# A change to a kernel

A Trainium2 kernel in raw Bass. Each change is traced through the code before it is run; then its result is given, and at the end why.

## The inputs

From the reference program:

~~~python
D_MODEL = 2048
BATCH = 1
SEQ = 256
DEPTH = 2
DEC_BATCH = 8
DEC_SEQ = 1
PAST_LEN = 2048
PAGE_SIZE = 128
N_EVEN = (DEPTH + 1) // 2
N_ODD = DEPTH // 2
MIX_W = D_MODEL
GLA_HEADS = 4
GLA_W = MIX_W // 2
GLA_DV = GLA_W // GLA_HEADS
GLA_KEY_W = GLA_W // 2
GLA_DK = GLA_KEY_W // GLA_HEADS
GLA_GATE_RANK = 16
GLA_GATE_TEMP = 16.0
POOL_W = MIX_W - GLA_W
POOL_WINDOWS = (2, 4, 8, 16)
POOL_GROUPS = len(POOL_WINDOWS)
POOL_GC = POOL_W // POOL_GROUPS
POOL_PAST = max(POOL_WINDOWS) - 1
EVEN_IN = 2 * GLA_KEY_W + 2 * GLA_W + GLA_GATE_RANK + POOL_W
HGRN_W = MIX_W // 2
HGRN_DK = 128
HGRN_HEADS = HGRN_W // HGRN_DK
HGRN_DV = HGRN_W // HGRN_HEADS
CONF_W = MIX_W - HGRN_W
CONV_W = 31
CONV_PAST = CONV_W - 1
ODD_IN = 4 * HGRN_W + 2 * CONF_W
D_FF = 4 * D_MODEL
LA_CHUNK = 64
EPS = 1e-6
MIN_GATE = 1e-30
kernel_name = 'hybrid_gla_pool_hgrn2_conformer_decode_step'
~~~

The reference program's inputs, by name, type and shape:

~~~text
x_prompt: float32 [1, 256, 2048]
x_sample: float32 [8, 1, 2048]
c_prompt: float32 [1, 2048]
c_sample: float32 [8, 2048]
state_gla: float32 [1, 8, 4, 128, 256]
state_pool: float32 [1, 8, 15, 1024]
state_hgrn: float32 [1, 8, 8, 128, 128]
state_conv: float32 [1, 8, 30, 1024]
w_ada: float32 [2, 2048, 12288]
b_ada: float32 [2, 12288]
norm_mix: float32 [2, 2048]
norm_mlp: float32 [2, 2048]
norm_final: float32 [2048]
ev_w_in: float32 [1, 2048, 4112]
ev_w_gate_up: float32 [1, 16, 512]
ev_b_gate: float32 [1, 512]
ev_gla_norm: float32 [1, 256]
ev_pool_w: float32 [1, 4, 256, 256]
ev_pool_scale: float32 [1, 1024]
ev_w_out: float32 [1, 2048, 2048]
od_w_in: float32 [1, 2048, 6144]
od_lb_raw: float32 [1, 1024]
od_hgrn_norm: float32 [1, 128]
od_conv_w: float32 [1, 31, 1024]
od_conv_b: float32 [1, 1024]
od_ln_g: float32 [1, 1024]
od_ln_b: float32 [1, 1024]
od_w_out: float32 [1, 2048, 2048]
mlp_w_up: float32 [2, 2048, 8192]
mlp_w_down: float32 [2, 8192, 2048]
~~~

## The kernel

This version passes the check below. Parts that the changes do not touch are left out, as marked.

~~~python
from contextlib import ExitStack
import numpy as np
import concourse.bass as bass
from concourse import mybir
F32 = mybir.dt.float32
F32R = mybir.dt.float32r
I32 = mybir.dt.int32
U8 = mybir.dt.uint8
ALU = mybir.AluOpType
ACT = mybir.ActivationFunctionType
AX = mybir.AxisListType
P = 128
D = 2048
KT = D // P
TP = 256
NS = 8
T = TP + NS
NC = NS + 1
GC = 256
MT = GC // P
# ... lines 21 to 26 left out
HG = 4
DK = 128
# ... lines 29 to 39 left out
VB = {"ev_b_gate": 0, "ev_gla_norm": 4, "ev_pool_scale": 6, "od_lb_raw": 14, "od_hgrn_norm": 22,
# ... lines 41 to 45 left out
G0 = {name: sum(n for _, n in GROUPS[:i]) for i, (name, _) in enumerate(GROUPS)}
ADA_IN0, ADA_OUT0, ADA_MLP0, ADA_ALL = 16, 32, 40, 96
def constants():
# ... lines 49 to 54 left out
    for g, w in enumerate(WINDOWS):
        inv[:, g, :] = 1.0 / np.minimum(np.arange(16) + 1, w).astype(np.float32)
    return {"ident": np.eye(P, dtype=np.float32), "masks": masks.reshape(CH, LEVELS * CH),
# ... lines 58 to 62 left out
CP = 32
OPAIRS = [0, 4, 6, 8]
VTURNS = [0, 6, 10, 14]
def idle(n):
    for _ in range(n):
        yield
# ... lines 69 to 74 left out
def build(nc, io, out):
    stack = ExitStack()
    with stack:
        used = [(nc.sbuf_base + 31) // 32 * 32]
        def at(name, shape, dt, offset):
            return nc.alloc_sbuf_tensor_at(name, shape, dt, offset=offset)
        def sb(name, shape, dt=F32):
            size = int(np.prod(shape[1:])) * (1 if dt == U8 else 4)
            offset = used[0]
            used[0] += (size + 31) // 32 * 32
            assert used[0] <= nc.sbuf_top, (name, used[0], nc.sbuf_top)
            return at(name, shape, dt, offset)
# ... lines 87 to 91 left out
        def sem(name):
            return stack.enter_context(nc.semaphore(name))
        x = sb("x", [P, KT, T])
# ... lines 95 to 97 left out
        w_hi = sb("w_hi", [P, NU, UW], F32R)
        o_araw = arena(KT * GC * 4)
        araw = at("araw", [P, 2, KT // 2, GC], F32, o_araw)
        mod = sb("mod", [P, 2, 96, NC])
        amod = sb("amod", [P, KT, NC])
        c_pad = sb("c_pad", [P, KT, CP])
        mod_rows = sb("mod_rows", [P, GC])
        mod_sum = sb("mod_sum", [P, MT, NC])
        bada = sb("bada", [P, 2, 96])
        va = sb("va", [P, 80])
        vb = sb("vb", [P, VB_ROWS])
        ident = sb("ident", [P, P])
        ones = sb("ones", [P, P])
        zero = sb("zero", [P, 1])
        masks = sb("masks", [P, LEVELS, CH], U8)
        inv_count = sb("inv_count", [P, len(WINDOWS), 16])
        lb = sb("lb", [P, 8])
# ... lines 115 to 120 stand in the diff
        pb = at("pb", [P, 2, TP], F32, o_rs)
        o_hid = arena(MT * T * 4)
        hid = at("hid", [P, MT, T], F32, o_hid)
        pa = at("pa", [P, 2, TP], F32, o_hid)
        g8 = sb("g8", [P, MT, NS])
        t8 = sb("t8", [P, KT, NS])
        wsum = sb("wsum", [P, MT, NS])
        decay8 = sb("decay8", [P, HG, NS])
        logp = sb("logp", [P, HG, T])
        o_sq = arena(2 * MT * T * 4)
        sq = at("sq", [P, 2, MT, T], F32, o_sq)
        hs = at("hs", [P, 4, TP], F32, o_sq)
# ... lines 133 to 146 left out
        gl = at("gl", [P, HG, T], F32, o_sq)
# ... lines 148 to 165 left out
        a_hi = at("a_hi", [P, AW], F32R, o_sq)
        a_lo = at("a_lo", [P, AW], F32R, o_sq + AW * 4)
        a_lr = at("a_lr", [16, T], F32, o_sq + 2 * AW * 4)
        o_tail = arena(4096)
        tail = at("tail", [CONV_TAIL, 1024], F32, o_tail)
        o_dec = [o_z + 16 * T * 4, o_araw]
        o_fac = [o_z + 32 * T * 4, o_araw + 8192]
        o_vT = [o_z + 40 * T * 4, o_mw + 4096]
        def pair(name, shape, offsets):
            return [at(f"{name}{layer}", shape, F32, offsets[layer]) for layer in range(2)]
# ... lines 176 to 188 stand in the diff
        pm = stack.enter_context(nc.psum_tensor("pm", [P, 4, 512], F32))
        raw_in = [[sem(f"raw_in{p}{h}") for h in range(2)] for p in range(2)]
        hi_ready = sem("hi_ready")
        lo_ready = sem("lo_ready")
        split_used = sem("split_used")
# ... lines 194 to 203 left out
        ident_in = sem("ident_in")
# ... lines 205 to 255 left out
        vtr_ready = sem("vtr_ready")
        dec8_ready = sem("dec8_ready")
        kmask_ready = sem("kmask_ready")
        kv_psum = sem("kv_psum")
        st_in = [sem(f"st_in{i}") for i in range(4)]
        st_ready = sem("st_ready")
# ... lines 262 to 267 stand in the diff
        dif_ready = sem("dif_ready")
        exp_ready = sem("exp_ready")
        fac_ready = sem("fac_ready")
        right_ready = sem("right_ready")
        end_ready = sem("end_ready")
# ... lines 273 to 277 left out
        s2_ready = sem("s2_ready")
        o_psum = sem("o_psum")
# ... lines 280 to 295 left out
        cv_done = sem("cv_done")
        lb_exp = sem("lb_exp")
        y_ready = sem("y_ready")
        y_psum = sem("y_psum")
# ... lines 300 to 318 stand in the diff
            n = HG * HEADS[q]["dv"]
            at_ = (b % HEADS[q]["bufs"]) * n
            return sts[HEADS[q]["layer"]][:, at_ // 1024, at_ % 1024:at_ % 1024 + n]
        def transfers(q, b):
            i = b % HEADS[q]["bufs"]
            before = sum(len(range(i, NS, HEADS[r]["bufs"])) for r in range(q) if i < HEADS[r]["bufs"])
            return before + b // HEADS[q]["bufs"] + 1
# ... lines 326 to 331 left out
        def _(sp):
# ... lines 333 to 357 left out
            sp.dma_start(ident[:, :], io["ident"]).then_inc(ident_in, 16)
# ... lines 359 to 383 left out
            def mlp_layer(l):
                def chunk(f, rates):
                    g = G0[f"up{l}_0"] + CHUNK_GROUPS * f
                    for b in range(2):
# ... lines 388 to 392 left out
                        elif isinstance(f, int) and n < 0:
# ... lines 394 to 418 left out
        def _(pool):
# ... lines 420 to 423 left out
            for name, row in VA.items():
                src = io[name]
                n = 16 if name == "norm_final" else 32
                src = src.rearrange("(k p) -> k p", p=P) if name == "norm_final" else src.rearrange("l (k p) -> (l k) p", p=P)
                pool.dma_start(va_rows[row:row + n, :], src).then_inc(const_in, 16)
            for name, row in VB.items():
                src = io[name].rearrange("l (k p) -> (l k) p", p=P)
                pool.dma_start(vb_rows[row:row + src.shape[0], :], src).then_inc(const_in, 16)
# ... lines 432 to 438 left out
            def scales(r):
# ... lines 440 to 442 left out
                for k in range(1, KT, 2):
                    if k >= 5:
                        pool.wait_ge(h_ready, KT * r + k - 3)
                    step(nc.gpsimd.tensor_tensor(hs[:, k % 4, :], x[:, k, 0:TP], rstd[:, 0:TP], ALU.mult))
                    nc.gpsimd.tensor_tensor(hs[:, k % 4, :], hs[:, k % 4, :], amod[:, k, 0:1].broadcast_to([P, TP]),
                                            ALU.mult).then_inc(hs_odd, 1)
            def states(q):
                h = HEADS[q]
                n = HG * h["dv"]
                nb = h["bufs"]
                if h["layer"] == 0:
                    src, dst, hsl = io["state_gla"][0], out["new_gla_sample"][0], slice(0, HG)
                else:
                    src, dst, hsl = io["state_hgrn"][0], out["new_hgrn_sample"][0], slice(h["q"], h["q"] + HG)
                def load(b):
                    pool.dma_start(state(q, b).rearrange("p (h v) -> p h v", h=HG),
                                   src[b, hsl].rearrange("h k v -> k h v")).then_inc(st_in[b % nb], 16)
                pool.wait_ge(o_psum, OPAIRS[q + 1])
                for b in range(nb):
                    load(b)
                for b in range(NS):
                    pool.wait_ge(st_ready, NS * q + b + 1)
                    pool.dma_start(dst[b, hsl].rearrange("h k v -> k h v"),
                                   state(q, b).rearrange("p (h v) -> p h v", h=HG)).then_inc(st_out[b % nb], 16)
# ... lines 467 to 470 left out
            def level_shares(q):
                zq = HEADS[q]["q"]
# ... lines 473 to 480 left out
                if q == 2:
                    pool.wait_ge(o8_psum, NS * q)
                    pool.wait_ge(small_out, 16 * (SMALL_OUTS - 1))
                    for b in range(NS - HEADS[1]["bufs"], NS):
                        pool.wait_ge(st_out[b % HEADS[1]["bufs"]], 16 * transfers(1, b))
                differ(0)
                for lv in range(LEVELS):
# ... lines 488 to 502 left out
                    nc.gpsimd.tensor_tensor(fr, qr, dr, ALU.mult).then_inc(right_ready, 1)
            def prompt_state(q):
                h = HEADS[q]
                name, hsl = ("new_gla_prompt", slice(0, HG)) if h["layer"] == 0 else ("new_hgrn_prompt", slice(h["q"], h["q"] + HG))
                pool.wait_ge(s2_ready, q + 1)
                pool.dma_start(out[name][0, 0, hsl].rearrange("h k v -> k h v"),
                               s2s[h["layer"]][:, 0:HG * h["dv"]].rearrange("p (h v) -> p h v", h=HG)).then_inc(small_out, 16)
# ... lines 510 to 525 left out
            for g, w in enumerate(WINDOWS):
                src, width, bufs = u[:, 2 * g:2 * g + 2, :], 1, [pa, pb]
                while width < w:
# ... lines 529 to 532 left out
                    src, width = dst, 2 * width
# ... lines 534 to 556 left out
        def _(pe):
# ... lines 558 to 605 left out
            def ada_group(a, banks):
# ... lines 607 to 611 left out
                for h in range(2):
                    if isinstance(a, int) and a < ADA_IN0:
                        i = 2 * a + h
                        pe.wait_ge(ada_first_in[i % 4], 16 * (i // 4 + 1))
                        src = araw_first[:, i % 4, :, :]
                    else:
                        pe.wait_ge(ada_in[h], 16 * (a - (ADA_IN0 - 1)))
                        src = araw[:, h, :, :]
# ... lines 620 to 625 left out
            def ada_turn(a, banks):
# ... lines 627 to 630 left out
                for m in range(MT):
                    last = turn(flipped[:, m * P:(m + 1) * P], mod_rows[:, m * P:(m + 1) * P], P)
                last.then_inc(turned, 1)
            def turn(dst, src, rows):
                return nc.tensor.transpose(dst, src, ident[0:rows, 0:rows])
            pe.wait_ge(ident_in, 16)
            pe.wait_ge(c_silu, 1)
            for k in range(KT):
                last = turn(pm[:, 1, k * NC:(k + 1) * NC], cs_rows[:, k * P:(k + 1) * P], NC)
# ... lines 640 to 644 left out
            turn(pm[:, 0, 0:80], va_rows[:, :], 80)
            turn(pm[:, 0, 80:80 + VB_ROWS], vb_rows[:, :], VB_ROWS)
            turn(pm[:, 0, 128:224], ba_rows[:, 0, :], 96)
            turn(pm[:, 0, 224:320], ba_rows[:, 1, :], 96).then_inc(tr_ready, 1)
# ... lines 649 to 659 left out
            for r in range(4):
                for k in range(4 * r, 4 * r + 4):
# ... lines 662 to 664 left out
                    for c in range(NCH):
                        turn(pm[:, b, c * P:(c + 1) * P], x_rows[:, c, k * P:(k + 1) * P], P)
                    turn(pm[:, b, TP:T], xs_rows[:, k * P:(k + 1) * P], NS).then_inc(tr_ready, 1)
# ... lines 668 to 679 left out
            def recurrence(q):
                hd = HEADS[q]
                nv, dv, zq, zk, zv = hd["nv"], hd["dv"], hd["q"], hd["k"], hd["v"]
                vt, fac, kdT, v8 = vTs[hd["layer"]], facs[hd["layer"]], kdTs[hd["layer"]], v8s[hd["layer"]]
                def turn_values(t):
                    if q == 0:
                        pe.wait_ge(evacuated, 4 + t + 1)
                    if t:
                        pe.wait_ge(vtr_ready, VTURNS[q] + t)
                    for c in range(NCH):
                        for m in range(2):
                            last = turn(pm[:, 2, (2 * c + m) * P:(2 * c + m + 1) * P],
                                        z[:, zv + 2 * t + m, c * CH:(c + 1) * CH], P)
                    last.then_inc(vtr_psum, 1)
                for i in range(SETS):
                    if i == 0:
# ... lines 696 to 699 left out
                        if q == 2:
                            pe.wait_ge(o8_taken, q)
                        pe.wait_ge(q_scaled, 1)
                        lhs = [[z[:, zk + h, c * CH:(c + 1) * CH] for h in range(HG)] for c in range(NCH)]
                        rhs = [[z[:, zq + h, c * CH:(c + 1) * CH] for h in range(HG)] for c in range(NCH)]
# ... lines 705 to 715 left out
                    if i in (2, 4, 6) and i // 2 <= nv // 2:
# ... lines 717 to 720 left out
                for c in range(NCH):
                    for h in range(HG):
                        last = turn(pm[:, c, h * P:(h + 1) * P], fac[:, 1, h, c * CH:(c + 1) * CH], P)
                last.then_inc(kd_psum, 1)
                yield
                if nv == 8:
# ... lines 727 to 729 left out
                pe.wait_ge(vtr_ready, VTURNS[q] + nv // 2)
                for h in range(HG):
                    o = h * dv
                    last = nc.tensor.matmul(in_banks(hd["sum_banks"], o, dv), kdT[:, 0, h * DK:(h + 1) * DK],
                                            vt[:, 0, o:o + dv], start=True, stop=True)
                last.then_inc(s1_psum, 1)
                yield
                for h in range(HG):
                    o = h * dv
                    if o == 512:
                        pe.wait_ge(s1_ready, q + 1)
                    last = nc.tensor.matmul(in_banks(hd["end_banks"], o, dv), kdT[:, 1, h * DK:(h + 1) * DK],
                                            vt[:, 1, o:o + dv], start=True, stop=True)
# ... lines 743 to 746 left out
                for jj in range(nv // 2):
                    if jj == 1:
                        pe.wait_ge(s2_ready, q + 1)
                    if jj == 3:
                        pe.wait_ge(o_ready, OPAIRS[q] + 1)
                    for m in range(2):
                        j = 2 * jj + m
                        h = j * P // dv
                        first, second = pm[:, hd["o_banks"][jj], m * TP:m * TP + CH], pm[:, hd["o_banks"][jj], m * TP + CH:(m + 1) * TP]
                        nc.tensor.matmul(first, vt[:, 0, j * P:(j + 1) * P], scores[:, 0, h, :], start=True, stop=True)
                        nc.tensor.matmul(second, vt[:, 1, j * P:(j + 1) * P], scores[:, 1, h, :], start=True, stop=False)
                        last = nc.tensor.matmul(second, s1[:, j * P:(j + 1) * P], fac[:, 0, h, 0:CH], start=False, stop=True)
                    last.then_inc(o_psum, 1)
# ... lines 760 to 792 stand in the diff
                pe.wait_ge(rstd_ready, 1)
                for k in range(KT):
                    cols = slice(16 * k, 16 * k + P)
                    nc.tensor.matmul(pm[:, 0, 0:T], a_hi[:, cols], h_hi[:, k, :], start=(k == 0), stop=False)
                    nc.tensor.matmul(pm[:, 0, 0:T], a_hi[:, cols], h_lo[:, k, :], start=False, stop=False)
# ... lines 798 to 802 left out
                for h in range(3):
                    last = nc.tensor.matmul(pm[:, (1, 2, 0)[h], 0:T], gate_up[:, h * DK:(h + 1) * DK], a_lr[:, :], start=True, stop=True)
                last.then_inc(gate_psum, 1)
                yield
                pe.wait_ge(gz_ready, 1)
                nc.tensor.matmul(pm[:, 1, 0:T], gate_up[:, 3 * DK:4 * DK], a_lr[:, :], start=True, stop=True).then_inc(gate_psum, 1)
                yield
# ... lines 810 to 820 stand in the diff
                for r in range(2):
                    if r:
                        pe.wait_ge(ors_ready, 1)
                    for i in range(2):
# ... lines 825 to 832 left out
                for j in range(8):
                    last = turn(pm[0:POOL_TAIL, 1 + j // 4, (j % 4) * P:(j % 4 + 1) * P], z[:, 24 + j, T - POOL_TAIL:T], P)
# ... lines 835 to 877 left out
            for j in range(8):
                last = turn(pm[:, 0, j * TAPS:(j + 1) * TAPS], cw_rows[:, j * P:(j + 1) * P], TAPS)
# ... lines 880 to 885 left out
            for j in range(8):
                last = turn(pm[0:CONV_TAIL, 2 + j // 4, (j % 4) * P:(j % 4 + 1) * P],
# ... lines 888 to 890 left out
            for j in range(8):
                if j >= 2:
                    pe.wait_ge(past_taken, j)
                for a in range(2):
                    last = turn(pm[:, j % 2, a * 120:(a + 1) * 120], pastc[:, a, j * P:(j + 1) * P], 120)
# ... lines 896 to 909 left out
            pe.wait_ge(o_ready, OPAIRS[3])
# ... lines 911 to 919 left out
            for r in range(3):
                for b in range(4):
# ... lines 922 to 926 left out
                    for m in range(4):
                        k = 4 * b + m
                        if r < 2:
                            last = turn(pm[:, b, m * P:(m + 1) * P], x[:, k, r * P:(r + 1) * P], P)
                        else:
                            last = turn(pm[0:NS, b, m * P:(m + 1) * P], x[:, k, TP:T], P)
                    last.then_inc(y_psum, 1)
        @block.scalar
        def _(act):
# ... lines 936 to 939 left out
            def hi(g, u, p):
# ... lines 941 to 944 left out
                nc.scalar.activation(w_hi[:, u, :], raw[:, p, u, :], ACT.Copy).then_inc(hi_ready, 1)
# ... lines 946 to 966 left out
            def rms(r, sums, tail_only=False):
                act.wait_ge(ss_done, sums)
                step(nc.scalar.activation(lnv[:, :], pm[:, 0, 0:T], ACT.Ln, bias=eps_t[:, :], scale=1.0 / D))
                nc.scalar.activation(rstd[:, :], lnv[:, :], ACT.Exp, scale=-0.5).then_inc(rstd_ready, 1)
            def modulate(r, l, sh):
                act.wait_ge(t8_ready, r + 1)
                nc.scalar.activation(h_hi[:, :, TP:T], t8[:, :, :], ACT.Copy).then_inc(h8_hi, 1)
# ... lines 974 to 982 left out
            nc.scalar.activation(c_pad[:, :, 0:NC], pm[:, 1, 0:KT * NC].rearrange("p (k n) -> p k n", n=NC),
                                 ACT.Copy).then_inc(tr_taken, 1)
# ... lines 985 to 997 left out
            nc.scalar.activation(a_hi[:, 0:KT * 16], a_w[:, :, :].rearrange("p k n -> p (k n)"), ACT.Copy).then_inc(aw_hi, 1)
            def decays(q, lv):
                dec = decs[HEADS[q]["layer"]]
# ... lines 1001 to 1014 left out
            def recurrence(q):
                hd = HEADS[q]
                nv, zv = hd["nv"], hd["v"]
                layer = hd["layer"]
                vt, dec, kdT, v8 = vTs[layer], decs[layer], kdTs[layer], v8s[layer]
                def take_values(t):
                    act.wait_ge(vtr_psum, VTURNS[q] + t + 1)
                    nc.scalar.activation(vt[:, :, 2 * t * P:(2 * t + 2) * P], pm[:, 2, :].rearrange("p (c n) -> p c n", c=NCH),
                                         ACT.Copy).then_inc(vtr_ready, 1)
                for lv in range(1, LEVELS + 1):
                    yield
                    i = lv - 1
                    if i in (2, 4, 6) and i // 2 <= nv // 2:
# ... lines 1028 to 1036 left out
                nc.scalar.activation(kdT[:, :, :], pm[:, 0:2, :], ACT.Copy).then_inc(kd_ready, 1)
                yield
                if nv == 8:
# ... lines 1040 to 1042 left out
                for i, b in enumerate(hd["sum_banks"]):
                    last = nc.scalar.activation(s1[:, 512 * i:512 * (i + 1)], pm[:, b, :], ACT.Copy)
# ... lines 1045 to 1047 left out
                for jj in range(nv // 2):
                    act.wait_ge(o_psum, OPAIRS[q] + jj + 1)
                    nc.scalar.activation(z[:, zv + 2 * jj:zv + 2 * jj + 2, 0:TP],
                                         pm[:, hd["o_banks"][jj], :].rearrange("p (m t) -> p m t", m=2), ACT.Copy).then_inc(o_ready, 1)
                    yield
                def mask_keys(b):
                    if b >= NS:
# ... lines 1055 to 1069 stand in the diff
                yield
                for b in range(NS + 1):
                    mask_keys(b + 2)
                    yield
            def mix_high(n, batches):
                for i, (dst, src) in enumerate(batches):
                    if i >= 2:
                        act.wait_ge(mix_f32, n + i - 1)
                    nc.scalar.activation(h_hi[:, dst:dst + 4, :], z[:, src:src + 4, :], ACT.Copy).then_inc(mix_hi, 1)
            def mixer0():
                yield from idle(7)
# ... lines 1081 to 1083 left out
                yield
                act.wait_ge(evacuated, 2)
                nc.scalar.activation(z[:, 0:4, :], z[:, 0:4, :], ACT.Copy, scale=float(DK) ** -0.5).then_inc(q_scaled, 1)
                yield
                decay_steps(0)
# ... lines 1089 to 1098 stand in the diff
                yield
                act.wait_ge(oss_psum, 2)
                nc.scalar.activation(logp[:, 2, :], pm[:, 2, 0:T], ACT.Ln, bias=eps_t[:, :], scale=1.0 / 256)
                step(nc.scalar.activation(logp[:, 3, :], pm[:, 0, 0:T], ACT.Ln, bias=eps_t[:, :], scale=1.0 / 256))
                act.wait_ge(ors_ready, 1)
                nc.scalar.activation(logp[:, :, :], logp[:, :, :], ACT.Exp, scale=-0.5).then_inc(ors_ready, 1)
# ... lines 1105 to 1107 left out
                nc.scalar.activation(tail[0:POOL_TAIL, :].rearrange("p (a n) -> p a n", a=2), pm[0:POOL_TAIL, 1:3, :],
                                     ACT.Copy).then_inc(tail_ready, 1)
                yield
                yield
                for g in range(4):
                    act.wait_ge(pool_psum, g + 1)
                    for e in range(2):
                        j = 2 * g + e
                        last = nc.scalar.activation(z[:, 40 + j, :], pm[:, e, 0:T], ACT.Copy,
                                                    scale=vb[:, VB["ev_pool_scale"] + j:VB["ev_pool_scale"] + j + 1])
# ... lines 1118 to 1121 left out
                nc.scalar.activation(h_hi[:, 0:4, :], z[:, 40:44, :], ACT.Copy).then_inc(mix_hi, 1)
# ... lines 1123 to 1126 left out
                nc.scalar.activation(h_hi[:, 4:8, :], z[:, 44:48, :], ACT.Copy).then_inc(mix_hi, 1)
# ... lines 1128 to 1130 left out
                nc.scalar.activation(h_hi[:, 8:12, :], z[:, 8:12, :], ACT.Copy).then_inc(mix_hi, 1)
# ... lines 1132 to 1143 left out
            nc.scalar.activation(h_hi[:, 12:16, :], z[:, 12:16, :], ACT.Copy).then_inc(mix_hi, 1)
# ... lines 1145 to 1165 left out
            def z_evac(i, p):
                act.wait_ge(split_used, NU * (g3 + i) + NU)
                off = 2 * i * T
                nc.scalar.activation(zf[:, bass.ds(off, MT * T)].rearrange("p (a t) -> p a t", a=MT), bank2(p),
                                     ACT.Copy).then_inc(evacuated, 1)
            hi_phase(16, g3, after=z_evac)
            act.wait_ge(tail_psum, 2)
            nc.scalar.activation(tail[0:CONV_TAIL, :].rearrange("p (a n) -> p a n", a=2), pm[0:CONV_TAIL, 2:4, :],
                                 ACT.Copy).then_inc(tail_ready, 1)
            def sigmoids(q):
                zk = HEADS[q]["k"]
                nc.scalar.activation(logp[:, :, :], z[:, zk:zk + 4, :], ACT.Sigmoid)
                nc.scalar.activation(z[:, zk:zk + 4, :], z[:, zk:zk + 4, :], ACT.Sigmoid, scale=-1.0).then_inc(sig_ready, 1)
# ... lines 1179 to 1187 left out
            nc.scalar.activation(mean[:, :], pm[:, 0, 0:T], ACT.Copy, scale=1.0 / 1024).then_inc(ln_mean, 1)
# ... lines 1189 to 1192 left out
            step(nc.scalar.activation(lnv[:, :], pm[:, 1, 0:T], ACT.Ln, bias=eps_t[:, :], scale=1.0 / 1024))
            nc.scalar.activation(rstd[:, :], lnv[:, :], ACT.Exp, scale=-0.5).then_inc(ln_rstd, 1)
# ... lines 1195 to 1205 left out
            act.wait_ge(s2_ready, 2)
            sigmoids(2)
            logs(2)
            act.wait_ge(st_ready, 2 * NS)
# ... lines 1210 to 1212 left out
            act.wait_ge(o_ready, OPAIRS[3])
            act.wait_ge(o8_taken, 3)
            nc.scalar.activation(z[:, 0:8, :], z[:, 16:24, :], ACT.Square).then_inc(osq_ready, 1)
            for r in range(2):
                act.wait_ge(oss_psum, 3 + r)
                rs = z[:, 8 + 4 * r:12 + 4 * r, :]
                step(nc.scalar.activation(rs, pm[:, :, 0:T], ACT.Ln, bias=eps_t[:, :], scale=1.0 / 128))
                nc.scalar.activation(rs, rs, ACT.Exp, scale=-0.5).then_inc(ors_ready, 1)
# ... lines 1221 to 1229 left out
            for r in range(3):
                for b in range(4):
                    act.wait_ge(y_psum, 4 * r + b + 1)
                    rows, dst = (P, y_rows[:, r, b * 512:(b + 1) * 512]) if r < 2 else (NS, ys_rows[:, b * 512:(b + 1) * 512])
                    nc.scalar.activation(dst, pm[0:rows, b, :], ACT.Copy).then_inc(y_taken, 1)
        @block.vector
        def _(dve):
# ... lines 1237 to 1249 left out
            def lo_phase(count, n, evac, last_next=None, loop_work=None, a0=None):
                def body(i, p, nxt, work=None):
# ... lines 1252 to 1256 left out
                    elif work:
# ... lines 1258 to 1275 left out
            def ada_add(a, banks):
                dve.wait_ge(turned, a + 1)
                parts = ada_banks(banks)[1][:, 0:GC].rearrange("p (m q n) -> p m n q", m=MT, n=CP)[:, :, 0:NC, :]
                nc.vector.tensor_reduce(mod_sum[:, :, :], parts, AX.X, ALU.add).then_inc(summed, 1)
                dve.wait_ge(summed, a + 1)
                nc.vector.tensor_tensor(modf[:, bass.ds(2 * a, 2), :], mod_sum[:, :, :],
                                        badaf[:, bass.ds(2 * a, 2)].unsqueeze(2).broadcast_to([P, 2, NC]),
                                        ALU.add).then_inc(mod_ready, 1)
# ... lines 1284 to 1292 left out
            def up_evac(h):
                def f(i, p, g, between=None):
# ... lines 1295 to 1300 left out
                    nc.vector.tensor_tensor(hid[:, :, :], hid[:, :, :], hid[:, :, :], ALU.mult).then_inc(hid_sq, 1)
# ... lines 1302 to 1308 left out
            def res_evac(r, l, gate):
                def f(i, p, g, between=None):
# ... lines 1311 to 1313 left out
                    nc.vector.tensor_tensor(g8[:, :, :], bank2(p)[:, :, TP:T], mod[:, l, bass.ds(gate + k, 2), 1:NC],
                                            ALU.mult).then_inc(gate8_done, 1)
                    for m in range(MT):
                        xa = x[:, bass.ds(k + m, 1), 0:TP].rearrange("p a t -> p (a t)")
                        ga = mod[:, l, bass.ds(gate + k + m, 1), 0:1].rearrange("p a t -> p (a t)")
                        last = nc.vector.scalar_tensor_tensor(xa, ps[:, MT * p + m, 0:TP], ga, xa, ALU.mult, ALU.add)
# ... lines 1320 to 1322 left out
                    nc.vector.tensor_tensor(x8, x8, g8[:, :, :], ALU.add).then_inc(x_ready, 1)
# ... lines 1324 to 1326 left out
            def gains(r, l, norm0, sc):
                nc.vector.scalar_tensor_tensor(
                    amod[:, :, :], mod[:, l, sc:sc + KT, :], 1.0,
                    va[:, norm0:norm0 + KT].unsqueeze(2).broadcast_to([P, KT, NC]), ALU.add, ALU.mult).then_inc(amod_ready, 1)
                dve.wait_ge(amod_ready, r + 1)
            def modulate(r, l, sh):
                dve.wait_ge(rstd_ready, r + 1)
                step(nc.vector.tensor_tensor(t8[:, :, :], x[:, :, TP:T], amod[:, :, 1:NC], ALU.mult))
                step(nc.vector.tensor_tensor(t8[:, :, :], t8[:, :, :],
                                             rstd[:, TP:T].unsqueeze(1).broadcast_to([P, KT, NS]), ALU.mult))
                nc.vector.tensor_tensor(t8[:, :, :], t8[:, :, :], mod[:, l, sh:sh + KT, 1:NC], ALU.add).then_inc(t8_ready, 1)
                def scale(k):
                    if k % 2:
                        return
                    nc.vector.scalar_tensor_tensor(hs[:, k % 4, :], x[:, k, 0:TP], amod[:, k, 0:1], rstd[:, 0:TP],
                                                   ALU.mult, ALU.mult).then_inc(hs_even, 1)
                def low(k):
                    dve.wait_ge(hh_ready, KT * r + k + 1)
                    nc.vector.scalar_tensor_tensor(h_lo[:, k, 0:TP], hs[:, k % 4, :], mod[:, l, sh + k, 0:1],
                                                   h_hi[:, k, 0:TP].bitcast(F32), ALU.add, ALU.subtract).then_inc(h_ready, 1)
                for k in range(3):
                    scale(k)
                dve.wait_ge(h8_hi, r + 1)
                nc.vector.tensor_tensor(h_lo[:, :, TP:T], t8[:, :, :], h_hi[:, :, TP:T].bitcast(F32), ALU.subtract)
                for k in range(KT):
                    low(k)
                    if k + 3 < KT:
                        if k:
                            dve.wait_ge(h_ready, KT * r + k)
                        scale(k + 3)
# ... lines 1357 to 1379 left out
            raw_lb = vb[:, VB["od_lb_raw"]:VB["od_lb_raw"] + 8]
            nc.vector.tensor_tensor(lb[:, :], raw_lb, raw_lb, ALU.subtract).then_inc(filled, 1)
            dve.wait_ge(lb_exp, 1)
            step(nc.vector.reciprocal(oml[:, :], sm[:, :]))
# ... lines 1384 to 1389 stand in the diff
            ada_add(ADA_IN0 - 1, "ps")
            dve.wait_ge(mod_ready, ADA_IN0)
            gains(0, 0, VA["norm_mix"], SC1)
            n0 = G0["in0"]
# ... lines 1394 to 1404 left out
            def recurrence(q):
                hd = HEADS[q]
                nv, dv, zq, zk, zv = hd["nv"], hd["dv"], hd["q"], hd["k"], hd["v"]
                dec, fac, s2 = decs[hd["layer"]], facs[hd["layer"]], s2s[hd["layer"]]
                def take(i):
# ... lines 1410 to 1412 left out
                    for c in range(NCH):
                        prod = pm[:, c, :].rearrange("p (h t) -> p h t", h=HG)
                        if i == 0:
                            last = nc.vector.tensor_tensor(scores[:, c, :, :], prod,
                                                           ident[:, :].unsqueeze(1).broadcast_to([P, HG, CH]), ALU.mult)
# ... lines 1418 to 1423 left out
                for lv in range(LEVELS):
# ... lines 1425 to 1428 left out
                    kl, _ = halves(z[:, zk:zk + HG, 0:TP], w)
                    left, right = halves(logp[:, :, 0:TP], w)
                    mid = left[:, :, :, w - 1:w].broadcast_to([P, HG, TP // (2 * w), w])
                    nc.vector.tensor_tensor(right, right, mid, ALU.add).then_inc(prefix_ready, 1)
                    nc.vector.tensor_tensor(fl, kl, dl, ALU.mult).then_inc(fac_ready, 1)
# ... lines 1434 to 1445 left out
                nc.vector.tensor_tensor(fac[:, 1, :, :], z[:, zk:zk + HG, 0:TP], dec[:, 1, :, :], ALU.mult).then_inc(fac_ready, 1)
# ... lines 1447 to 1449 left out
                nc.vector.tensor_tensor(fac[:, 0, :, 0:CH], z[:, zq:zq + HG, CH:TP], dec[:, 0, :, 0:CH], ALU.mult).then_inc(fac_ready, 1)
                yield
                yield from idle(3 if nv == 8 else 2)
                dve.wait_ge(kv1_psum, q + 1)
                dve.wait_ge(s1_ready, q + 1)
                for h in range(HG):
                    o = h * dv
                    last = nc.vector.scalar_tensor_tensor(s2[:, o:o + dv], s1[:, o:o + dv], dec[:, 0, h, CH - 1:CH],
# ... lines 1458 to 1464 stand in the diff
                    dve.wait_ge(st_in[b % hd["bufs"]], 16 * transfers(q, b))
                    for h in range(HG):
# ... lines 1467 to 1478 stand in the diff
                    nc.vector.tensor_tensor(h_lo[:, dst:dst + 4, :], z[:, src:src + 4, :],
                                            h_hi[:, dst:dst + 4, :].bitcast(F32), ALU.subtract).then_inc(mix_ready, 1)
            def mixer0():
                yield from idle(4)
# ... lines 1483 to 1487 left out
                for h in range(3):
                    last = nc.vector.tensor_scalar(logp[:, h, :], pm[:, (1, 2, 0)[h], 0:T], vb[:, b0 + h:b0 + h + 1], None, ALU.add)
# ... lines 1490 to 1492 left out
                nc.vector.tensor_scalar(logp[:, 3, :], pm[:, 1, 0:T], vb[:, b0 + 3:b0 + 4], None, ALU.add).then_inc(gz_ready, 1)
                dve.wait_ge(gz_ready, 2)
                nc.vector.scalar_tensor_tensor(glf, lpf, -1.0, lpf, ALU.mult, ALU.min).then_inc(gz_ready, 1)
                yield
                yield
                dve.wait_ge(gl_ready, 1)
                step(nc.vector.scalar_tensor_tensor(lpf, lpf, 0.0, glf, ALU.min, ALU.subtract))
                nc.vector.tensor_scalar(lpf, lpf, 1.0 / 16.0, None, ALU.mult).then_inc(logp_ready, 1)
# ... lines 1501 to 1506 stand in the diff
                    dve.wait_ge(st_out[b % 2], 16 * transfers(0, b))
                for g, w in enumerate(WINDOWS):
                    b = g // 2
                    c0 = (g % 2) * 240
                    past = pm[:, b, c0:c0 + 240].rearrange("p (j b r) -> p j b r", j=2, r=POOL_PAST)
                    u8 = z[:, 24 + 2 * g:26 + 2 * g, TP:T]
                    d8 = z[:, 32 + 2 * g:34 + 2 * g, TP:T]
                    step(nc.vector.tensor_reduce(wsum[:, :, :], past[:, :, :, POOL_PAST - w + 1:POOL_PAST], AX.X, ALU.add))
                    step(nc.vector.tensor_tensor(wsum[:, :, :], wsum[:, :, :], u8, ALU.add))
# ... lines 1516 to 1523 stand in the diff
                yield
                dve.wait_ge(ors_ready, 2)
                gn = VB["ev_gla_norm"]
                for m in range(2):
                    o_ = z[:, 8 + m:16:2, :]
                    last = nc.vector.scalar_tensor_tensor(o_, o_, vb[:, gn + m:gn + m + 1], logp[:, :, :], ALU.mult, ALU.mult)
                step(last)
                yield
                yield from idle(6)
# ... lines 1533 to 1535 left out
                nc.vector.tensor_tensor(z[:, 8:14, :], z[:, 8:14, :], z[:, 16:22, :], ALU.mult).then_inc(mix_f32, 1)
# ... lines 1537 to 1556 left out
            nc.vector.tensor_tensor(z[:, 14:16, :], z[:, 14:16, :], z[:, 22:24, :], ALU.mult).then_inc(mix_f32, 1)
# ... lines 1558 to 1583 left out
            nc.vector.tensor_tensor(z[:, 32:40, :], z[:, 32:40, :], z[:, 40:48, :], ALU.mult).then_inc(cv_in, 1)
            dve.wait_ge(cv_in, 1)
            PER_BLOCK = TAPS + 1
            def conv(j, s):
                src = zf[:, bass.ds((32 + j) * T, TP)]
                acc = [zf[:, bass.ds((40 + j) * T, TP)], acc1[:, :]]
                base = 1 + PER_BLOCK * j
                for shift in range(4 * s, min(4 * s + 4, TAPS)):
# ... lines 1592 to 1594 left out
                    if shift == 0:
                        bias = vb[:, bass.ds(VB["od_conv_b"] + j, 1)]
                        ins = nc.vector.tensor_scalar(a, src, wt, bias, ALU.mult, ALU.add)
                    elif shift == 1:
                        dve.wait_ge(conv_step, base)
                        nc.vector.memset(a[:, 0:1], 0.0)
                        ins = nc.vector.tensor_scalar(a[:, 1:TP], src[:, 0:TP - 1], wt, None, ALU.mult)
                    else:
                        dve.wait_ge(conv_step, base + (shift - 1))
                        ins = nc.vector.scalar_tensor_tensor(a[:, shift:TP], src[:, 0:TP - shift], wt, a[:, shift:TP],
                                                             ALU.mult, ALU.add)
                    ins.then_inc(conv_step, 1)
                if s == 7:
                    dve.wait_ge(conv_step, base + TAPS)
                    nc.vector.tensor_tensor(acc[0], acc[0], acc[1], ALU.add).then_inc(conv_step, 1)
            lo_phase(16, n3, None, loop_work=conv)
            dve.wait_ge(evacuated, n3 + 16)
            for j in range(8):
# ... lines 1613 to 1615 left out
                nc.vector.tensor_tensor(cprod[:, :, :], past, wj, ALU.mult).then_inc(past_taken, 1)
                dve.wait_ge(past_taken, 2 + j)
                step(nc.vector.tensor_reduce(t8[:, j, :], cprod[:, :, :], AX.X, ALU.add))
            new, cb = t8[:, 8:16, :], VB["od_conv_b"]
            step(nc.vector.tensor_tensor(new, z[:, 32:40, TP:T], conv_w[:, :, TAPS - 1:TAPS].broadcast_to([P, 8, NS]), ALU.mult))
            step(nc.vector.tensor_tensor(new, new, t8[:, 0:8, :], ALU.add))
            nc.vector.tensor_tensor(z[:, 40:48, TP:T], new, vb[:, cb:cb + 8].unsqueeze(2).broadcast_to([P, 8, NS]),
                                    ALU.add).then_inc(cv_done, 1)
            def gate_inputs(q):
                zk = HEADS[q]["k"]
                dve.wait_ge(sig_ready, q)
                for h in range(HG):
                    c = HEADS[q]["q"] + h
                    nc.vector.tensor_scalar(z[:, zk + h, :], z[:, zk + h, :], oml[:, c:c + 1], None, ALU.mult)
                    last = nc.vector.tensor_scalar(logp[:, h, :], logp[:, h, :], oml[:, c:c + 1], lb[:, c:c + 1], ALU.mult, ALU.add)
# ... lines 1631 to 1633 left out
                step(nc.vector.tensor_scalar(lpf, lpf, MIN_GATE, TWO60, ALU.max, ALU.mult))
                nc.vector.tensor_scalar(lpf, lpf, 1.0, None, ALU.min).then_inc(ln_in, 1)
            def log_decays(q):
                dve.wait_ge(ln_out, q)
                nc.vector.tensor_tensor(lpf, lpf, gzf, ALU.add).then_inc(logp_ready, 1)
# ... lines 1639 to 1646 left out
            step(nc.vector.tensor_tensor(cvz, cvz, rstd[:, :].unsqueeze(1).broadcast_to([P, 8, T]), ALU.mult))
            for j in range(8):
                g_, b_ = VB["od_ln_g"] + j, VB["od_ln_b"] + j
                last = nc.vector.tensor_scalar(z[:, 40 + j, :], z[:, 40 + j, :], vb[:, g_:g_ + 1], vb[:, b_:b_ + 1], ALU.mult, ALU.add)
# ... lines 1651 to 1653 left out
            for b in range(NS - HEADS[1]["bufs"], NS):
                dve.wait_ge(st_out[b % HEADS[1]["bufs"]], 16 * transfers(1, b))
# ... lines 1656 to 1663 left out
            for i in range(2):
                a = 16 + 4 * i
                nc.vector.tensor_tensor(z[:, a:a + 4, :], z[:, a:a + 4, :], z[:, a + 8:a + 12, :], ALU.mult).then_inc(mix_f32, 1)
# ... lines 1667 to 1675 left out
            for k in range(KT):
                c = VA["norm_final"] + k
                nc.vector.scalar_tensor_tensor(x[:, k, :], x[:, k, :], va[:, c:c + 1], rstd[:, :], ALU.mult, ALU.mult).then_inc(y_ready, 1)
# ... lines 1679 to 1687 left out
def kernel(**inputs):
# ... lines 1689 to 1692 left out
    for name, a in list((n, inputs[n]) for n in INPUTS) + list(constants().items()):
        a = np.ascontiguousarray(a)
        arrays[f"in_{name}"] = a
        io[name] = nc.dram_tensor(f"in_{name}", a.shape, mybir.dt.from_np(a.dtype), kind="ExternalInput").ap()
# ... lines 1697 to 1701 left out
~~~

## The check

Each version is built for the chip and then run in the instruction-level simulator with its race detector on. The run must end, and the outputs must be finite and agree with the reference within bounds. A version can fail by a data race, a semaphore race, a deadlock, NaN or inf, wrong values, a read of memory that it has not written, or a refusal by the build. The simulator fills memory that was never written with NaN and refuses most reads of bytes that still belong to an earlier tile.

## Change 1, to the kernel above

~~~diff
--- before.py
+++ after.py
@@ -115,6 +115,7 @@
         oml = sb("oml", [P, 8])
         sm = sb("sm", [P, 8])
         eps_t = sb("eps_t", [P, 1])
+        own = sb("own", [P, NS])
         o_rs = arena(2 * T * 4)
         rstd = at("rstd", [P, T], F32, o_rs)
         lnv = at("lnv", [P, T], F32, o_rs + T * 4)
@@ -176,13 +177,15 @@
         decs = pair("dec", [P, 2, HG, TP], o_dec)
         facs = pair("fac", [P, 2, HG, TP], o_fac)
         sts = pair("st", [P, 2, 1024], o_fac)
-        v8s = pair("v8", [NS, 1024], o_dec)
+        v8s = pair("v8", [64, 2, 256], o_dec)
         kdTs = pair("kdT", [P, NCH, HG * DK], [o + 4096 for o in o_dec])
         s2s = pair("s2", [P, 1024], [o + 4096 for o in o_dec])
         vTs = [at(f"vT{layer}", [P, NCH, (1024, 512)[layer]], F32, o_vT[layer]) for layer in range(2)]
         scores = at("scores", [P, NCH, HG, CH], F32, o_sq)
-        kmask = at("kmask", [NS, 2, HG * DK], F32, o_sq)
-        k8 = at("k8", [NS, HG * DK], F32, o_hid)
+        kmask = at("kmask", [64, 2, 2, DK], F32, o_sq)
+        k8 = at("k8", [64, 2, DK], F32, o_hid)
+        o8_rows = at("o8_rows", [P, 256], F32, o_sq + 2048)
+        q_own = at("q_own", [P, HG, NS * CP], F32, o_tail)
         s1 = at("s1", [P, 1024], F32, o_tail)
         pastu = at("pastu", [120, 1024], F32, o_z + 20 * T * 4)
         ps = stack.enter_context(nc.psum_tensor("ps", [P, 4, 512], F32))
@@ -262,6 +265,11 @@
         st_out = [sem(f"st_out{i}") for i in range(4)]
         o8_psum = sem("o8_psum")
         o8_taken = sem("o8_taken")
+        q_ready = sem("q_ready")
+        q_cleared = sem("q_cleared")
+        o8_out = sem("o8_out")
+        o8_turned = sem("o8_turned")
+        own_ready = sem("own_ready")
         sc_psum = sem("sc_psum")
         sc_taken = sem("sc_taken")
         prefix_ready = sem("prefix_ready")
@@ -300,19 +308,16 @@
         y_taken = sem("y_taken")
         small_out = sem("small_out")
         y_out = sem("y_out")
-        HEADS = [dict(layer=0, nv=8, dv=256, q=0, k=4, v=8, bufs=2, sum_banks=(2, 0), end_banks=(1, 2), o_banks=(0, 1, 2, 0),
-                      v8_banks=(2, 0)),
-                 dict(layer=1, nv=4, dv=128, q=0, k=8, v=16, bufs=4, sum_banks=(2,), end_banks=(1,), o_banks=(2, 0),
-                      v8_banks=(2,)),
-                 dict(layer=1, nv=4, dv=128, q=4, k=12, v=20, bufs=4, sum_banks=(2,), end_banks=(1,), o_banks=(2, 0),
-                      v8_banks=(2,))]
+        HEADS = [dict(layer=0, nv=8, dv=256, q=0, k=4, v=8, bufs=2, sum_banks=(2, 0), end_banks=(1, 2), o_banks=(0, 1, 2, 0)),
+                 dict(layer=1, nv=4, dv=128, q=0, k=8, v=16, bufs=4, sum_banks=(2,), end_banks=(1,), o_banks=(2, 0)),
+                 dict(layer=1, nv=4, dv=128, q=4, k=12, v=20, bufs=4, sum_banks=(2,), end_banks=(1,), o_banks=(2, 0))]
         SETS = 1 + LEVELS
         def halves(t, w):
             v = t.rearrange("p h (n s w) -> p h n s w", s=2, w=w)
             return v[:, :, :, 0, :], v[:, :, :, 1, :]
-        def kv_bank(q, b, o):
+        def kv_bank(q, h):
             dv = HEADS[q]["dv"]
-            return pm[:, o // 512 if dv == 256 else b % 2, o % 512:o % 512 + dv]
+            return pm[:, h // 2, (h % 2) * dv:(h % 2 + 1) * dv]
         def in_banks(banks, o, dv):
             return pm[:, banks[o // 512], o % 512:o % 512 + dv]
         def state(q, b):
@@ -760,33 +765,45 @@
                     yield
                 pe.wait_ge(s2_ready, q + 1)
                 pe.wait_ge(o_ready, OPAIRS[q + 1])
-                for h in range(HG):
-                    last = turn(pm[0:NS, 1, h * P:(h + 1) * P], z[:, zk + h, TP:T], P)
+                def to_strip(bank, h, at_, src):
+                    s = 32 * (h // 2)
+                    return nc.tensor.matmul(pm[s:s + 32, bank, at_:at_ + P], z[:, src, T - 32:T], ident[:, :],
+                                            start=True, stop=True, tile_position=(0, s))
+                for i in range(2):
+                    for h in (i, 2 + i):
+                        last = to_strip(1, h, i * DK, zk + h)
                 last.then_inc(vtr_psum, 1)
-                for j in range(nv):
-                    last = turn(pm[0:NS, hd["v8_banks"][j // 4], (j % 4) * P:(j % 4 + 1) * P], z[:, zv + j, TP:T], P)
+                for i in range(2):
+                    for m in range(dv // P):
+                        for h in (i, 2 + i):
+                            last = to_strip(2, h, i * dv + m * P, zv + h * dv // P + m)
                 last.then_inc(vtr_psum, 1)
                 yield
                 pe.wait_ge(vtr_ready, VTURNS[q + 1])
+                pe.wait_ge(q_ready, q + 1)
                 for b in range(NS + 1):
                     if b < NS:
                         pe.wait_ge(kmask_ready, NS * q + b + 1)
-                        if b and dv == 256:
+                        if b:
                             pe.wait_ge(st_ready, NS * q + b)
-                        elif b > 1:
-                            pe.wait_ge(st_ready, NS * q + b - 1)
-                        for h in range(HG):
-                            o = h * dv
-                            last = nc.tensor.matmul(kv_bank(q, b, o), kmask[:, b % 2, h * DK:(h + 1) * DK],
-                                                    v8[:, o:o + dv], start=True, stop=True)
+                        for i in range(2):
+                            for h in (i, 2 + i):
+                                s = 32 * (h // 2)
+                                last = nc.tensor.matmul(kv_bank(q, h), kmask[s:s + 32, b % 2, i, :], v8[s:s + 32, i, 0:dv],
+                                                        start=True, stop=True, tile_position=(s, 0))
                         last.then_inc(kv_psum, 1)
                     if b:
                         pe.wait_ge(st_ready, NS * q + b)
-                        for j in range(nv):
-                            last = nc.tensor.matmul(pm[:, 2, j * NS + b - 1:j * NS + b], state(q, b - 1)[:, j * P:(j + 1) * P],
-                                                    z[:, zq + j * P // dv, TP + b - 1:TP + b], start=True, stop=True)
+                        for h in range(HG):
+                            last = nc.tensor.matmul(pm[h * CP:(h + 1) * CP, 2, 0:dv], q_own[:, h, (b - 1) * CP:b * CP],
+                                                    state(q, b - 1)[:, h * dv:(h + 1) * dv], start=(b == 1), stop=(b == NS),
+                                                    tile_position=(0, h * CP))
                         last.then_inc(o8_psum, 1)
                     yield
+                pe.wait_ge(o8_out, q + 1)
+                for m in range(dv // P):
+                    last = turn(pm[:, 0, m * P:(m + 1) * P], o8_rows[:, m * P:(m + 1) * P], P)
+                last.then_inc(o8_turned, 1)
             def mixer0():
                 yield from idle(3)
                 pe.wait_ge(aw_lo, 1)
@@ -810,11 +827,12 @@
                 yield from idle(5)
                 pe.wait_ge(gz_ready, 2)
                 yield from recurrence(0)
+                yield
+                pe.wait_ge(o8_taken, 1)
                 pe.wait_ge(past_in, 16)
                 for j in range(8):
                     last = turn(pm[:, j // 4, (j % 4) * 120:(j % 4 + 1) * 120], pastu[:, j * P:(j + 1) * P], 120)
                 last.then_inc(past_psum, 1)
-                yield
                 yield
                 pe.wait_ge(past_taken, 1)
                 pe.wait_ge(osq_ready, 1)
@@ -1055,15 +1073,16 @@
                         return
                     if b >= 2:
                         act.wait_ge(kv_psum, NS * q + b - 1)
-                    nc.scalar.activation(kmask[:, b % 2, :], k8[:, :], ACT.Copy,
-                                         scale=ident[0:NS, b:b + 1]).then_inc(kmask_ready, 1)
+                    nc.scalar.activation(kmask[:, b % 2, :, :], k8[:, :, :], ACT.Copy,
+                                         scale=own[0:64, b:b + 1]).then_inc(kmask_ready, 1)
                 act.wait_ge(vtr_psum, VTURNS[q + 1] - 1)
-                nc.scalar.activation(k8[:, :], pm[0:NS, 1, :], ACT.Copy).then_inc(vtr_ready, 1)
+                nc.scalar.activation(k8[:, :, :], pm[0:64, 1, 0:2 * DK].rearrange("p (i n) -> p i n", i=2),
+                                     ACT.Copy).then_inc(vtr_ready, 1)
                 act.wait_ge(vtr_psum, VTURNS[q + 1])
                 act.wait_ge(s2_ready, q + 1)
-                for i, b in enumerate(hd["v8_banks"]):
-                    last = nc.scalar.activation(v8[:, 512 * i:512 * (i + 1)], pm[0:NS, b, :], ACT.Copy)
-                last.then_inc(vtr_ready, 1)
+                nc.scalar.activation(v8[:, :, 0:hd["dv"]], pm[0:64, 2, 0:2 * hd["dv"]].rearrange("p (i n) -> p i n", i=2),
+                                     ACT.Copy).then_inc(vtr_ready, 1)
+                act.wait_ge(own_ready, 1)
                 act.wait_ge(vtr_ready, VTURNS[q + 1] - 1)
                 mask_keys(0)
                 mask_keys(1)
@@ -1089,10 +1108,10 @@
                 yield
                 yield from idle(2)
                 yield from recurrence(0)
+                yield
                 act.wait_ge(o_ready, OPAIRS[1])
                 act.wait_ge(o8_taken, 1)
                 nc.scalar.activation(z[:, 0:8, :], z[:, 8:16, :], ACT.Square).then_inc(osq_ready, 1)
-                yield
                 yield
                 act.wait_ge(oss_psum, 1)
                 nc.scalar.activation(logp[:, 0:2, :], pm[:, 0:2, 0:T], ACT.Ln, bias=eps_t[:, :], scale=1.0 / 256).then_inc(ors_ready, 1)
@@ -1384,6 +1403,9 @@
             step(nc.vector.tensor_tensor(sm[:, :], sm[:, :], oml[:, :], ALU.mult))
             step(nc.vector.tensor_tensor(lb[:, :], sm[:, :], sm[:, :], ALU.subtract))
             step(nc.vector.tensor_scalar(oml[:, :], lb[:, :], -1.0, 1.0, ALU.mult, ALU.add))
+            dve.wait_ge(ident_in, 16)
+            nc.vector.tensor_reduce(own[:, :], ident[:, :].rearrange("p (h c) -> p c h", c=32)[:, 32 - NS:32, :],
+                                    AX.X, ALU.add).then_inc(own_ready, 1)
             for a in range(6, ADA_IN0):
                 ada_add(a - 1, "ps")
                 ada_rows(a, "ps")
@@ -1458,7 +1480,13 @@
                                                           in_banks(hd["end_banks"], o, dv), ALU.mult, ALU.add)
                 last.then_inc(s2_ready, 1)
                 yield
-                yield from idle(nv // 2 + 1)
+                yield from idle(nv // 2)
+                dve.wait_ge(o_psum, OPAIRS[q + 1])
+                dve.wait_ge(s2_ready, q + 1)
+                nc.vector.memset(q_own[:, :, :], 0.0).then_inc(q_cleared, 1)
+                dve.wait_ge(q_cleared, q + 1)
+                nc.vector.tensor_copy(q_own[:, :, 0:(NS - 1) * (CP + 1) + 1:CP + 1], z[:, zq:zq + HG, TP:T]).then_inc(q_ready, 1)
+                yield
                 dve.wait_ge(dec8_ready, q + 1)
                 for b in range(NS):
                     dve.wait_ge(kv_psum, NS * q + b + 1)
@@ -1467,12 +1495,15 @@
                         o = h * dv
                         s_ = state(q, b)[:, o:o + dv]
                         last = nc.vector.scalar_tensor_tensor(s_, s_, decay8[:, h, b:b + 1],
-                                                              kv_bank(q, b, o), ALU.mult, ALU.add)
+                                                              kv_bank(q, h), ALU.mult, ALU.add)
                     last.then_inc(st_ready, 1)
                     yield
                 dve.wait_ge(o8_psum, NS * (q + 1))
-                nc.vector.tensor_copy(z[:, zv:zv + nv, TP:T], pm[:, 2, 0:nv * NS].rearrange("p (j b) -> p j b", b=NS)).then_inc(o8_taken, 1)
-                yield
+                nc.vector.tensor_copy(o8_rows[:, 0:dv], pm[:, 2, 0:dv]).then_inc(o8_out, 1)
+                yield
+                dve.wait_ge(o8_turned, q + 1)
+                turned8 = pm[:, 0, 0:dv].rearrange("p (m h n) -> p m h n", h=HG, n=CP)[:, :, :, 0:NS]
+                nc.vector.tensor_copy(z[:, zv:zv + nv, TP:T].rearrange("p (h m) b -> p m h b", h=HG), turned8).then_inc(o8_taken, 1)
             def mix_low(n, batches):
                 for i, (dst, src) in enumerate(batches):
                     dve.wait_ge(mix_hi, n + i + 1)
@@ -1501,6 +1532,7 @@
                 yield
                 yield from idle(3)
                 yield from recurrence(0)
+                yield
                 dve.wait_ge(past_psum, 1)
                 dve.wait_ge(evacuated, 12)
                 for b in range(NS - 2, NS):
@@ -1516,8 +1548,6 @@
                     last = nc.vector.scalar_tensor_tensor(d8, wsum[:, :, :], 1.0 / w, u8, ALU.mult, ALU.subtract)
                     if g < 3:
                         step(last)
-                    if g == 1:
-                        yield
                 last.then_inc(past_taken, 1)
                 yield
                 yield
~~~

### Trace

1. Hunks in order.
- `own` [P, 8], 32 B of SBUF.
- `v8s` becomes [64, 2, 256], `kmask` [64, 2, 2, 128], `k8` [64, 2, 128]; `o8_rows` is placed at `o_sq + 2048` and `q_own` at `o_tail`.
- Five semaphores.
- `v8_banks` is dropped from `HEADS`; `kv_bank(q, h)` uses pm bank `h // 2`.
- PE: `to_strip` matmuls into banks 1 and 2, row-tiled kv matmuls, column-tiled accumulation in bank 2, final turns into bank 0.
- PE `mixer0`: a yield moves and an `o8_taken` wait is added.
- ACT: kmask, k8 and v8 copies; a yield moves.
- DVE: `own`, `q_own`, the kv bank, `o8_rows`, the turned copy, and yields in `mixer0`.

2. `own`. `rearrange("p (h c) -> p c h", c=32)[:, 24:32, :]` summed over h gives own[p, b] = 1 where p % 32 = 24 + b. The write follows `dve.wait_ge(ident_in, 16)`. ACT reads it after `act.wait_ge(own_ready, 1)`. Ordered.

3. Overlays, in bytes.
- `kmask`: 2·2·128·4 = 2048, at o_sq 0..2047. `o8_rows`: 1024, at 2048..3071. The arena is 2·2·264·4 = 4224, so both fit and are disjoint.
- `k8`: 1024 of hid's 2112.
- `v8`: 2048, below kdT/s2 at +4096. It covers dec[:, 0, 0:2]. The last printed dec reader, the s2 sum, is ordered by `act.wait_ge(s2_ready, q + 1)`.
- `q_own`: 4·256·4 = 4096, exactly the `o_tail` arena, shared with `s1` and `tail`.

4. Does `q_own` clobber a live `s1`? PE reads s1 in the o matmuls and DVE reads it in the s2 sum. The memset follows `dve.wait_ge(o_psum, OPAIRS[q + 1])` and `dve.wait_ge(s2_ready, q + 1)`, which cover both. The copy after the memset waits on `q_cleared`; a same-engine overwrite needs that, and it is there. PE waits on `q_ready`. For q = 0 the next tenant is `tail`, written by ACT after it has waited on `o8_taken` 1, which lies behind every q_own read. For the next `s1` write, PE's `s1_psum` follows the o8 matmuls in program order, and the Trainium skill (TensorE: Matmul & The Clock Gate) states that matmuls complete in program order.

5. Strips. `z[:, src, T - 32:T]` is columns 232..263, a [128, 32] stationary; with `ident` moving, the output is [32, 128] at partitions s = 0 or 32, and `tile_position=(0, s)` matches that start. Row 24 + b is decode column 256 + b. Head h goes to strip h // 2, slot i = h % 2. Keys: bank 1 columns i·128. Values: bank 2 columns i·dv + m·128, source `zv + h * dv // P + m`; for q = 0, h = 3, m = 1 that is 8 + 6 + 1 = 15, column 384, so 512 columns just fill the bank. ACT's `(i n)` views match.
The 24 leading rows hold prompt data. They are finite: keys are evacuated values and the value blocks are the outputs behind `pe.wait_ge(o_ready, OPAIRS[q + 1])`. `own` zeroes their keys, so each product is 0.

6. Counts. vtr_psum gets one increment for keys and one for values; VTURNS rises by 6, 4, 4 = nv/2 + 2. ACT increments `vtr_ready` once for k8 and once for v8. `act.wait_ge(vtr_psum, VTURNS[q + 1] - 1)` for q = 0 is 5: four value turns plus the keys. Consistent.

7. kv matmuls. Row tiles 0 and 32 could overlap in time; do they share a bank? h 0, 1 have s = 0 and bank 0; h 2, 3 have s = 32 and bank 1. Different row tiles write different banks, which is what the Trainium skill's PSUM page demands. Both operands start at partition s, matching `tile_position=(s, 0)`. Two heads in one bank are each a complete group (start and stop); the second start clears bits, not data.
Trip b = 0: kmask_ready 1, then four matmuls and kv_psum 1. b = 1: `st_ready` 1 means DVE has read banks 0 and 1 before they are overwritten. b = 7: st_ready 7. No collision with DVE. kmask slot reuse: ACT at b = 2 waits kv_psum 1.

8. o8 accumulation. The slice 0:232:33 has 8 elements, index 33b = 32b + b. The stationary block b − 1 therefore has one live column, b − 1. Output for head h goes to partitions 32h..32h+31 in bank 2, so the four open groups lie in four quadrants. `start=(b == 1)` clears each quadrant once; kv writes between trips hit banks 0 and 1 only. The v8 copy out of bank 2 precedes, through `pe.wait_ge(vtr_ready, VTURNS[q + 1])`. At b = 8 the group stops and o8_psum reaches NS(q + 1). Rows 8..31 are written as zeros, so `o8_rows` reads nothing unwritten.

9. Turn back. PE waits `o8_out`; bank 0 was last read by DVE under st_ready NS(q + 1), which PE waited for at b = 8. Column m·128 + 32h + n holds value m·128 + p of head h, sample n. The view `p m h n` cut to 8 goes to `(h m)` blocks: z[zv + h·(dv/128) + m]. Correct for dv = 256 and 128. `o8_rows` is overwritten later by DVE, after `o8_turned`. Could another o_sq tenant intrude meanwhile? The pool's `differ` destination and `gzf` are left out; the printed o_sq views of this phase are `scores` and `kmask`, both ordered.

10. Deadlock by slots. Let D be the slot of kv trip 0. DVE previously idled nv/2 + 1; now nv/2 plus one slot with q_own, still D. The q_own slot D − 1 needs o_psum from PE slot D − 2; PE needs q_ready at D. At D + b PE waits st_ready b, from DVE's slot D + b − 1. DVE's o8_rows copy is D + 8, PE's turns D + 9, DVE's taken copy D + 9, PE's past turns D + 10, DVE's past sums D + 10. ACT's Square moves to D + 10, after o8_taken of D + 9. The removed yields restore the older slots: PE waits past_taken and osq at D + 11. No wait points forward.

11. Later users of the banks. For q = 0, `pe.wait_ge(o8_taken, 1)` guards the past turns in bank 0. For q = 2, `pe.wait_ge(o8_taken, q)` guards its first set. After q = 2, ACT's Square waits o8_taken 3. The exact matmul lines after `pe.wait_ge(o_ready, OPAIRS[3])` are left out; the squares they consume carry that order.

12. Operand legality. ACT reads [64, 2, 128] from PSUM with a [64, 1] scale; DVE reads at most one PSUM tensor per instruction; the turned copy has three free dimensions. Column tile 96 and row tile 32 are allowed starts.

13. Weighing. No fault follows from the printed lines. The riskiest new access is `q_own` over `s1` and `tail`; the paired `o_psum`/`s2_ready` waits and the later `o8_taken` wait close it. What remains uncertain is unseen o_sq tenants and the interleaving in left-out lines. The forecast is that the version passes.

Verdict before the run: it passes the check (chance of passing: 80 in 100).

### Result

The version passed the check. It also gave the right result on a Trainium2 chip.

## Why change 1 passed

A near version failed with a data race:

~~~text
RaceCondition: Single-core race (core 0)
WRITE(pa_76) without proper synchronization with prior op READ(o8_rows_132) which is PE instruction #2079, but this WRITE is only synchronized with PE instructions through #2054.
Prior Instruction I-4814 :  PE Matmult wait:S[o8_out]>=1 out=[dt.float32@pm_set:[[2048, 128], [1, 128]]] in=[dt.float32@ident_62_set:[[128, 128], [1, 128]], dt.float32@o8_rows_132_set:[[256, 128], [1, 128]]] start_tensor_calc=True stop_tensor_calc=True is_transpose=True tile_size=(128, 128) tile_position=(0, 0) 
[cut]
~~~

From that version to this one:

~~~diff
--- before.py
+++ after.py
@@ -185,5 +185,5 @@
         kmask = at("kmask", [64, 2, 2, DK], F32, o_sq)
         k8 = at("k8", [64, 2, DK], F32, o_hid)
-        o8_rows = at("o8_rows", [P, 256], F32, o_hid + 1024)
+        o8_rows = at("o8_rows", [P, 256], F32, o_sq + 2048)
         q_own = at("q_own", [P, HG, NS * CP], F32, o_tail)
         s1 = at("s1", [P, 1024], F32, o_tail)
~~~

The easiest place to break is the home of `o8_rows`, the last PE operand of a recurrence. The passing line is `o8_rows = at("o8_rows", [P, 256], F32, o_sq + 2048)`: bytes 2048..3071 of a 4224-byte arena, past `kmask` at 0..2047. `scores` (4096 bytes) also covers them, but its PE readers come before the o8 matmuls whose count `dve.wait_ge(o8_psum, NS * (q + 1))` awaits.

The near version put it at `o_hid + 1024`, bytes 1024..2047. `pa = at("pa", [P, 2, TP], F32, o_hid)` covers 0..2047, so `o8_rows` was exactly `pa[:, 1, :]`. The windows loop uses `bufs = [pa, pb]` as scratch. The message names the pair: a write of `pa_76` against the read of `o8_rows_132` by I-4814, the PE turn that waits `o8_out`. The write was synchronized with PE only through #2054; the read is #2079.

The writer is likely Pool; its engine is cut and its waits are left out. The deciding rule comes from the message: an overwrite must be ordered after the earlier read. The move removes the shared bytes. `k8`, at `o_hid` 0..1023, still shares `pa[:, 0, :]`; its ACT reads are likely covered by the wait reaching #2054, and the passing run reports no race.

The trace in hindsight. The forecast was right. Step 9 came closest: it asked whether another tenant could intrude on `o8_rows` in the `o_sq` arena, and found the printed ones ordered, though it cited no line for `scores`. Step 3 checked that `o8_rows` and `kmask` are disjoint. One sentence of step 12 is false: it says that ACT reads [64, 2, 128] from PSUM with a [64, 1] scale, but the copy from PSUM into `k8` carries no scale, and the copy scaled by `own` reads `k8` in SBUF; the forecast did not turn on it. Also, step 3 recorded `k8` as 1024 of 2112 bytes without noticing `pa` on the same arena, and step 13 named `q_own` as the riskiest access instead of the placement of `o8_rows`. Steps 9, 10 and 11 rested partly on left-out lines. The pass settles for the simulator the doubts about unseen `o_sq` tenants and the slot interleaving; the chip run reports the right result.

To carry over. When a change adds a scratch buffer inside a shared arena and reads it late, list every other name on those bytes and check that each one's next write waits for that last read, including writers on other engines.
